# A change to a kernel

A Trainium2 kernel in raw Bass. Each change is traced through the code before it is run; then its result is given, and at the end why.

## The inputs

From the reference program:

~~~python
D_MODEL = 1024
BATCH = 1
SEQ = 256
DEPTH = 2
GRID_W = 64
CTX_LEN = 256
N_MIXERS = 4
BLOCK = 128
WINDOW = 128
WIN_HEADS = 16
WIN_KV = 4
WIN_HD = 64
AX_HEADS = 8
AX_KV = 2
AX_HD = 128
ML_HEADS = 4
ML_DK = 128
ML_DV = 256
ML_CHUNK = 128
D_FF = 2816
ROPE_THETA = 10000.0
EPS = 1e-6
NEG = -1e30
DEPTH_2 = 1
HEAD_DIM = 64
N_NSA_HEADS = 8
N_NSA_KV = 2
NSA_GROUP = N_NSA_HEADS // N_NSA_KV
N_FOX_HEADS = 8
D_NSA = N_NSA_HEADS * HEAD_DIM
D_FOX = N_FOX_HEADS * HEAD_DIM
D_MIX = D_NSA + D_FOX
D_KV = N_NSA_KV * HEAD_DIM
D_PROJ = D_NSA + 6 * D_KV + 3 * N_NSA_HEADS + 3 * D_FOX + N_FOX_HEADS
CMP_BLOCK = 32
CMP_STRIDE = 16
CMP_HIDDEN = 128
SEL_BLOCK = 64
SEL_TOPK = 16
WINDOW_2 = 512
Q_BLOCK = 128
N_EXPERTS = 32
TOP_K = 4
D_FF_2 = D_MODEL
SWIGLU_LIMIT = 7.0
SWIGLU_ALPHA = 1.702
PLE_DIM = 256
NEG_2 = -1e30
FORCED_SCORE = 1e9
_drawn_inputs = setup_inputs
def setup_inputs(seed=0):
    out = dict(first_inputs(seed))
    for name, value in second_inputs(seed + 1).items():
        if name != "x":
            out[name + "_2"] = value
    return out
def setup_inputs(seed=0):
    import zlib
    import numpy as np
    out = dict(_drawn_inputs(seed))
    spreads = {}
    factors = {'win_q_norm': 4.206,
     'win_k_norm': 3.993,
     'win_sink': 8.0,
     'pe_cmp_k_2': 3.532,
     'b_router_2': 3.022,
     'b_up_2': 8.0,
     'b_down_2': 8.0,
     'ln_ple_2': 150.082,
     'ln_f_2': 22.85}
    for name, (base, spread) in spreads.items():
        noise = np.random.default_rng([zlib.crc32(name.encode()), seed]).standard_normal(out[name].shape)
        drawn = base * np.exp(spread * noise) if base else spread * noise
        out[name] = jnp.asarray(drawn.astype(out[name].dtype))
    for name, factor in factors.items():
        out[name] = (out[name] * factor).astype(out[name].dtype)
    return out
~~~

## The kernel

This version passes the check below. Parts that the changes do not touch are left out, as marked.

~~~python
from contextlib import ExitStack
import numpy as np
import concourse.bass as bass
from concourse import mybir
F32 = mybir.dt.float32
F32R = mybir.dt.float32r
I32 = mybir.dt.int32
ALU = mybir.AluOpType
ACT = mybir.ActivationFunctionType
AX_X = mybir.AxisListType.X
P = 128
D = 1024
KC = D // P
T = 256
TT = 2 * T
# ... lines 16 to 20 left out
WIN_HEADS, WIN_KV, HD = 16, 4, 64
# ... lines 22 to 25 left out
CMP_BLOCK, CMP_STRIDE, CMP_HIDDEN = 32, 16, 128
NCMP = (T - CMP_BLOCK) // CMP_STRIDE + 1
BLOCKS = 2 * NCMP + 1
NE, TOP_K = 32, 4
CAP = 64
# ... lines 31 to 35 left out
CELLS = 6
# ... lines 37 to 49 left out
TAB = {}
# ... lines 51 to 53 left out
    TAB[_name] = (_n, _w)
    _n += _w
NTAB = _n
# ... lines 57 to 74 left out
    plan, last, loads, at = {}, [None] * CELLS, [0] * CELLS, 0
# ... lines 76 to 96 left out
        at = (at + items) % CELLS
# ... lines 98 to 103 left out
NORMS = [dict(T=TT, shift=True, ready=None), dict(T=T, shift=True, ready=H_UPDATES["win_out"]),
# ... lines 105 to 120 left out
def build(nc, wdense, wmoe, small_d, tab_d, tab2_d, x_d, ctx_d, p_d, wg_d, wr_d, bup_d, bdown_d, out_d):
    with ExitStack() as stack:
        def sb(name, shape, dt=F32):
            return stack.enter_context(nc.sbuf_tensor(name, shape, dt))
        def sem(name):
            return stack.enter_context(nc.semaphore(name))
        ring = sb("ring", [P, MCELLS * CELL])
        ring_at = nc.sbuf_base - MCELLS * CELL * 4
        hT = sb("hT", [P, KC, TT])
        aT_ = sb("aT", [P, KC * TT])
        aT_at = nc.sbuf_base - KC * TT * 4
        A = sb("A", [P, 11264])
        A_at = nc.sbuf_base - 11264 * 4
        W = sb("W", [P, 3072])
# ... lines 135 to 137 left out
        tab = sb("tab", [P, NTAB])
# ... lines 139 to 147 left out
        ps = stack.enter_context(nc.psum_tensor("ps", [P, 8, 512], F32))
        def vec(name, a=0, b=None):
            o, w = SMALL[name]
            return small[:, o + a:o + (w if b is None else b)]
# ... lines 152 to 154 left out
        ident = table("ident")
# ... lines 156 to 166 left out
        def placed(name, at, size, parts=P):
# ... lines 168 to 193 left out
        def wait(e, s, value):
            if not isinstance(value, int) or value > 0:
                e.wait_ge(s, value)
# ... lines 197 to 227 left out
        def used(name, k, i):
# ... lines 229 to 236 left out
            if name in ("down0", "down1"):
                S = ffs[int(name[-1])]
# ... lines 239 to 248 left out
            if name == "gate":
# ... lines 250 to 253 left out
        q2 = A[:, 0:2048].rearrange("p (c k t) -> p c k t", c=4, k=2)
        kd2 = A[:, 2048:3072].rearrange("p (g k t) -> p g k t", g=2, k=2)
        kf2 = A[:, 3072:4096].rearrange("p (c t) -> p c t", c=4)
        kvc = A[:, 4096:5120].rearrange("p (k g t) -> p k g t", k=2, g=2)
        vsw = A[:, 5120:5632].rearrange("p (s n) -> p s n", s=2)
# ... lines 259 to 274 stand in the diff
            return tab2[:, o + a:o + (w if b is None else b)]
        tab2_in, gw_in, in_proj, in_copied = sem("tab2_in"), sem("gw_in"), sem("in_proj"), sem("in_copied")
# ... lines 277 to 283 stand in the diff
            return ring[:, k * CELL:(k + 2) * CELL].rearrange("p (q k h n) -> p k h q n", q=2, k=4, h=2)
        def down_cells(k):
# ... lines 286 to 327 left out
        wT_out, wT_ready = sem("wT_out"), sem("wT_ready")
        bias_out, bias_ready = sem("bias_out"), sem("bias_ready")
# ... lines 330 to 332 left out
        moe = {k: sem("moe_" + k) for k in MOE_SEMS}
        moe_landed = [sem(f"moe_landed{k}") for k in range(MCELLS)]
        def since(M, name):
            a, b, c = MOE_SEMS[name]
            return (a + PASSES * b + c) * M
# ... lines 338 to 345 stand in the diff
            with e.If(n > 0):
                body()
        def passes(e, M, body):
            if M == main:
                with e.Fori(0, PASSES) as p:
                    body(p, p)
            else:
                with e.Fori(0, LATER) as r:
                    with e.Fori(0, NE) as x:
# ... lines 355 to 362 left out
        def _(sp):
# ... lines 364 to 388 left out
            sp.dma_start(gw[:, 0], wg_d).then_inc(gw_in, 16)
            sp.dma_start(gw[:, 1], wr_d).then_inc(gw_in, 16)
            stream("w_in")
            sp.wait_ge(ffs[1]["down"], KC)
# ... lines 393 to 399 stand in the diff
            sp.dma_start(b_down, bdown_d).then_inc(bias_in, 16)
            sp.dma_start(hT[:, 0:2, T:TT], p_d).then_inc(p_in, 16)
            def load_cell(k, e):
                sp.dma_start(ring[:, k * CELL:(k + 1) * CELL], wmoe[ORDER[k] + e * MCELLS]).then_inc(moe_landed[k], 16)
            def expert_weights():
                for k in range(MCELLS):
                    if k < CELLS:
                        sp.wait_ge(*free(*PLAN["moe"]["first"][k]["before"]))
                    elif k == CELLS:
                        sp.wait_ge(w_out_done, KC)
# ... lines 410 to 436 left out
        def _(pool):
# ... lines 438 to 444 left out
            def ffn(L, Tn):
                S = ffs[L]
                act = ff.rearrange("p (c t) -> p c t", c=FC)
                with pool.Fori(0, 2) as i:
                    for j in range(11):
                        jj = i * 11 + j
                        b = j % 2
                        pool.wait_ge(S["silu"], jj + 1)
# ... lines 453 to 481 stand in the diff
                act.dma_start(small[:], small_d).then_inc(consts_in, 16)
                act.dma_start(tab[:], tab_d).then_inc(consts_in, 16)
                act.wait_ge(consts_in, 32)
                act.wait_ge(conds_ready, 1)
                act.activation(conds[:, :, 2:4], vec("cond").rearrange("p (k s) -> p k s", k=KC), ACT.Silu).then_inc(conds_ready, 1)
            def ada_copy(g):
                act.wait_ge(ada_out, 2 * g + 2)
                wait(act, ada_turned, g)
                act.activation(ada_rows, ps[:, 7, :], ACT.Copy).then_inc(ada_copied, 1)
# ... lines 491 to 504 left out
            def norm(n, src=None, before=lambda: None):
                x = NORMS[n]
                Tn, G = x["T"], x["groups"]
                src = hT if src is None else src
# ... lines 509 to 519 left out
                if x["split"]:
                    layer, which = n // 2, n % 2
                    for c in range(KC):
                        for s in range(Tn // T):
                            act.wait_ge(norm_scaled, x["scaled0"] + c * (Tn // T) + s + 1)
                            cols = slice(s * T, (s + 1) * T)
# ... lines 526 to 550 left out
            def win_attention():
                def exps(c):
                    for b in range(2):
                        st = stats[:, 32 * (c % 2):32 * (c % 2) + 32]
                        act.wait_ge(att_nm, 2 * c + b + 1)
                        for s in range(2):
                            L = winL[c % 2][:, b, s, :]
                            act.activation(L, L, ACT.Exp, bias=st[:, 4 + 2 * b + s:5 + 2 * b + s],
                                           accum_out=st[:, 8 + 2 * b + s:9 + 2 * b + s]).then_inc(att_e, 1)
                        act.activation(st[:, 12 + 2 * b:14 + 2 * b], st[:, 4 + 2 * b:6 + 2 * b], ACT.Exp,
                                       bias=vec("sink", 2 * c + b, 2 * c + b + 1)).then_inc(att_e, 1)
                def copies(c):
                    if c >= 1:
                        act.wait_ge(att_o, c)
                    for b in range(2):
                        for s in range(2):
                            act.wait_ge(att_t, 4 * c + 2 * b + s + 1)
                            act.activation(winPT[b][:, :, s * P:(s + 1) * P], ps[:, 4 + s, :].rearrange("p (k q) -> p k q", k=4),
                                           ACT.Copy).then_inc(att_pt, 1)
                def finish(c):
                    act.wait_ge(att_o, c + 1)
                    act.activation(aL[:, c, :], ps[:, 6, 0:T], ACT.Copy).then_inc(att_out, 1)
# ... lines 573 to 581 left out
            def ffn(L, Tn):
                S = ffs[L]
                bring_in(ACT.Silu, L)
                with act.Fori(0, 2) as i:
                    for j in range(11):
                        jj, b = i * 11 + j, j % 2
                        for s in range(2):
                            act.wait_ge(S["up"], jj * 2 + s + 1)
                            act.wait_ge(S["act"], jj - 1 if j else jj)
                            act.activation(ffn_buf(s, b, Tn), ps[:, 2 * b + s, 0:Tn], ACT.Copy,
                                           scale=conv(L, 1, s)[:, bass.ds(jj, 1)]).then_inc(S["center"], 1)
# ... lines 593 to 610 left out
            def block2_in():
                for f in range(16):
# ... lines 613 to 615 left out
                    src = ps[:, f % 4, 0:T]
# ... lines 617 to 630 left out
            def gates2():
                act.wait_ge(tm_proj, 4)
                act.wait_ge(gate_x, 1)
                act.activation(gates, ps[:, 7, 0:64].rearrange("p (s n) -> p s n", s=2)[:, :, 0:24], ACT.Sigmoid).then_inc(gate_a, 1)
                act.wait_ge(gate_x, 1)
                act.activation(gtmp[:, 16:32], gtmp[:, 0:16], ACT.Abs).then_inc(gate_a, 1)
                act.wait_ge(gate_a, 2)
                act.activation(gtmp[:, 32:48], gtmp[:, 16:32], ACT.Exp, scale=-1.0).then_inc(gate_a, 1)
                act.wait_ge(gate_a, 3)
                act.activation(gtmp[:, 48:64], gtmp[:, 32:48], ACT.Ln, bias=1.0).then_inc(gate_a, 1)
# ... lines 641 to 677 stand in the diff
                    act.activation(xt[:, i // 2, (i % 2) * 512:(i % 2 + 1) * 512], ps[:, 1 + i, :], ACT.Copy).then_inc(x_ready, 1)
            def route():
                act.wait_ge(route_x, ROUTE_EXP)
                for s in range(2):
                    act.activation(ew[:, s, :], lgx[:, s, 0:NE], ACT.Exp, bias=rst[:, s:s + 1]).then_inc(route_e, 1)
# ... lines 683 to 754 left out
        def _(dve):
# ... lines 756 to 841 left out
            def win_attention():
                def scores(c):
                    st = stats[:, 32 * (c % 2):32 * (c % 2) + 32]
                    dve.wait_ge(att_s, c + 1)
                    if c >= 2:
                        dve.wait_ge(att_t, 4 * (c - 1))
                    for b in range(2):
                        dve.memset(st[:, 30:31], 0.0)
                        for s in range(2):
                            dve.tensor_tensor_reduce(winL[c % 2][:, b, s, :], ps[:, 2 * b + s, :], table("band", s * TT, (s + 1) * TT), 1.0, -3e38,
                                                     ALU.add, ALU.max, st[:, 2 * b + s:2 * b + s + 1]).then_inc(att_l, 1)
                        dve.wait_ge(att_l, 4 * c + 2 * b + 2)
                        dve.tensor_scalar(st[:, 4 + 2 * b:6 + 2 * b], st[:, 2 * b:2 * b + 2], vec("sink", 2 * c + b, 2 * c + b + 1), -1.0,
                                          ALU.max, ALU.mult).then_inc(att_nm, 1)
                def sums(c):
                    st = stats[:, 32 * (c % 2):32 * (c % 2) + 32]
                    dve.wait_ge(att_e, 6 * c + 6)
                    dve.tensor_tensor(st[:, 16:20], st[:, 8:12], st[:, 12:16], ALU.add).then_inc(att_inv, 1)
                    dve.wait_ge(att_inv, 2 * c + 1)
                    dve.reciprocal(st[:, 20:24], st[:, 16:20]).then_inc(att_inv, 1)
                    dve.wait_ge(att_inv, 2 * c + 2)
                    for b in range(2):
                        for s in range(2):
                            L = winL[c % 2][:, b, s, :]
                            dve.tensor_scalar(L, L, st[:, 20 + 2 * b + s:21 + 2 * b + s], None, ALU.mult).then_inc(att_p, 1)
# ... lines 867 to 885 left out
            def ffn(L, Tn, after=None):
                S = ffs[L]
# ... lines 888 to 934 left out
            def block2_in():
                def step(ins):
                    ins.then_inc(gate_x, 1)
# ... lines 938 to 943 left out
                for k in range(2):
                    dve.wait_ge(tm_proj, 2 + k)
                    dve.tensor_copy(vf2[:, :, k * T:(k + 1) * T], ps[:, 5 + k, :].rearrange("p (s n) -> p s n", s=2)).then_inc(tm_copied, 1)
# ... lines 947 to 949 left out
                dve.tensor_tensor(as2(0), z, vec("b_fg").unsqueeze(1).broadcast_to([P, 2, 8]), ALU.add).then_inc(gate_x, 1)
                dve.wait_ge(gate_x, 1)
                dve.tensor_scalar(gtmp[:, 64:80], gtmp[:, 0:16], 0.0, None, ALU.min).then_inc(gate_x, 1)
# ... lines 953 to 1025 stand in the diff
                    dve.tensor_tensor(hT[:, n, 0:T], src(n), hT[:, n, 0:T], ALU.add).then_inc(h_updated, 1)
            def route():
                n = [0]
                def step(ins):
                    n[0] += 1
                    ins.then_inc(route_x, 1)
                def own():
                    dve.wait_ge(route_x, n[0])
                step(dve.memset(lgx[:, :, NE:NE + 8], -3e38))
# ... lines 1035 to 1071 left out
            def spill():
                n = [0]
                def step(ins):
                    n[0] += 1
                    ins.then_inc(spill_x, 1)
                def own():
                    dve.wait_ge(spill_x, n[0])
# ... lines 1079 to 1111 left out
            def experts(M):
# ... lines 1113 to 1117 left out
                def one(p, e):
# ... lines 1119 to 1121 left out
                    for s in range(2):
                        ins = dve.tensor_scalar(ohw[:, s, :].rearrange("p (h n) -> p h n", h=2), slot2, where[:, s, bass.ds(p, 1)], wt[:, s, bass.ds(e, 1)],
                                                ALU.is_equal, ALU.mult)
                    ins.then_inc(moe["ohw"], 1)
                    for j in range(2):
                        at = since(M, "glu") + p * 8 + 4 * j
# ... lines 1128 to 1179 left out
            norm(3)
            first_two(3, "up1")
            ffn(1, T, "w_in")
# ... lines 1183 to 1190 stand in the diff
            norm(5, oT2)
            for k in range(2, 4):
                split_item("w_out", k)
# ... lines 1194 to 1209 left out
        def _(pe):
# ... lines 1211 to 1216 left out
            def split_tile(out, name, k, half, a_hi, a_lo, signal, i=0):
                x = NORMS[dict(qkv=0, up0=1, sc_in=2, up1=3, w_in=4, w_out=5, gate=7)[name]]
                n, b, cols = split_count(name, k, i), k % 2, slice(half * P, half * P + P)
# ... lines 1220 to 1316 left out
                def scores(c):
                    g = c // 2
                    if c >= 1:
                        pe.wait_ge(att_l, 4 * c)
                    for s in range(2):
                        for b in range(2):
                            half = slice(64 * b, 64 * b + 64)
                            mm = pe.matmul(ps[:, 2 * b + s, :], qall[half, c, s * P:(s + 1) * P], kd[half, g * TT:(g + 1) * TT],
                                           start=True, stop=True)
                    mm.then_inc(att_s, 1)
                def transposes(c):
                    for b in range(2):
                        for s in range(2):
                            n = 4 * c + 2 * b + s
                            pe.wait_ge(att_p, n + 1)
                            if n >= 2:
                                pe.wait_ge(att_pt, n - 1)
                            for k in range(4):
                                mm = pe.transpose(ps[:, 4 + s, k * P:(k + 1) * P], winL[c % 2][:, b, s, k * P:(k + 1) * P], ident)
                            mm.then_inc(att_t, 1)
                def outputs(c):
                    g = c // 2
                    pe.wait_ge(att_pt, 4 * c + 4)
                    if c >= 1:
                        pe.wait_ge(att_out, c)
                    for k in range(4):
                        for b in range(2):
                            mm = pe.matmul(ps[64 * b:64 * b + 64, 6, 0:T], vall[:, k, g * HD:(g + 1) * HD], winPT[b][:, k, :],
                                           start=(k == 0), stop=(k == 3))
                    mm.then_inc(att_o, 1)
# ... lines 1347 to 1391 left out
            def short_conv():
                for n in range(24):
                    m, kind = n // 3, n % 3
# ... lines 1395 to 1400 left out
            def block2_in():
# ... lines 1402 to 1404 left out
                for item in range(11):
                    if item in (2, 9, 10):
                        bank = {2: 4, 9: 5, 10: 6}[item]
                        split_tokens([ps[:, bank, s * T:(s + 1) * T] for s in range(2)], "w_in", item, aL_hi, aL_lo, tm_proj)
                        continue
                    for half in range(2):
                        if f >= 4:
                            pe.wait_ge(in_copied, copied[f - 4])
# ... lines 1413 to 1417 left out
                                       start=(k == 0), stop=(k == KC - 1))
                mm.then_inc(tm_proj, 1)
# ... lines 1420 to 1501 stand in the diff
                        mm = pe.matmul(ps[:, 0, s * NE:(s + 1) * NE], aL[:, k, s * P:(s + 1) * P], gw[:, 1, k, :],
                                       start=(k == 0), stop=(k == KC - 1))
                mm.then_inc(route_proj, 1)
                for i in range(4):
                    for k in range(4):
                        c = (i % 2) * 4 + k
                        mm = pe.transpose(ps[:, 1 + i, k * P:(k + 1) * P], aL[:, c, (i // 2) * P:(i // 2 + 1) * P], ident)
# ... lines 1509 to 1515 left out
            def turn_weights():
                pe.wait_ge(bias_in, 48)
                for c in range(8):
                    q, h, gl = c // 4, c // 2 % 2, c % 2
                    at = q * 512 + gl * 256 + h * P
# ... lines 1521 to 1532 left out
            def experts(M):
# ... lines 1534 to 1550 left out
                def combine(p):
                    pe.wait_ge(moe["ohT"], since(M, "ohT") + p + 1)
                    pe.wait_ge(moe["y"], since(M, "y") + p + 1)
                    for n in range(4):
                        for h in range(2):
                            rows, f = slice(h * CAP, (h + 1) * CAP), 4 * h + n
# ... lines 1557 to 1602 left out
                    split_tile(ps[:, n % 4, T:TT], "gate", n // 2, n % 2, aL_hi, aL_lo, ple_proj)
# ... lines 1604 to 1660 left out
    inv = ROPE_THETA ** (-np.arange(freqs, dtype=np.float32) / np.float32(freqs))
# ... lines 1662 to 1670 left out
    dist = q - np.arange(T)[None, None, :]
    put2("dist", np.where(dist >= 0, -dist, FAR))
    put2("causal", np.where(dist >= 0, 0.0, NEG))
    dist = q - (np.arange(16)[None, None, :] * CMP_STRIDE + CMP_BLOCK - 1)
# ... lines 1675 to 1701 left out
    put("w_cmp2_k", np.tile(i["w_cmp2_k_2"][0], (1, 2)))
# ... lines 1703 to 1725 left out
    tab, tab2 = _tables()
# ... lines 1727 to 1746 left out
~~~

## The check

Each version is built for the chip and then run in the instruction-level simulator with its race detector on. The run must end, and the outputs must be finite and agree with the reference within bounds. A version can fail by a data race, a semaphore race, a deadlock, NaN or inf, wrong values, a read of memory that it has not written, or a refusal by the build. The simulator fills memory that was never written with NaN and refuses most reads of bytes that still belong to an earlier tile.

## Change 1, to the kernel above

~~~diff
--- before.py
+++ after.py
@@ -259,16 +259,21 @@
         vf2 = A[:, 5632:6656].rearrange("p (s n) -> p s n", s=2)
         tab2 = A[:, 6656:6656 + NTAB2]
         kcd = A[:, 8000:8032].rearrange("p (g c) -> p g c", g=2)
-        vcd = A[0:NCMP, 8032:8160].rearrange("p (g d) -> p g d", g=2)
         hid = A[:, 8160:8224].rearrange("p (k n) -> p k n", k=2)
         hid_rows = A[0:BLOCKS, 10560:10816].rearrange("p (k n) -> p k n", k=2)
         gates = A[:, 8256:8304].rearrange("p (s n) -> p s n", s=2)
         nls = A[:, 8304:8320].rearrange("p (s n) -> p s n", s=2)
         gtmp = A[:, 8320:8448]
         st2 = A[:, 8448:8512]
-        st_rows = [hT[:, :, T:TT], A[:, 8512:8512 + KC * T].rearrange("p (c t) -> p c t", c=KC)]
-        L2 = W[:, 0:2048].rearrange("p (b s k) -> p b s k", b=4, s=2)
-        PT2 = W[:, 2048:3072].rearrange("p (b k) -> p b k", b=2)
+        kind_units = [(c, kind) for c in range(4) for kind in (1, 2, 3)]
+        L2 = [W[:, 1024 * b:1024 * b + 1024].rearrange("p (h s k) -> p h s k", h=2, s=2) for b in range(2)]
+        PT2 = W[:, 2048:3072].rearrange("p (h k) -> p h k", h=2)
+        slopes = [A[:, 8512 + 1024 * b:9536 + 1024 * b].rearrange("p (h n) -> p h n", h=2) for b in range(2)]
+        head_of = A[:, 10816:10824]
+        hid_all = A[:, 10832:10960].rearrange("p (g h k) -> p g h k", g=2, h=4)
+        cmp_bias, cmp_L, cmp_PT = hT[:, 6, T:TT], hT[:, 7, T:TT], hT[:, 5, T:TT]
+        cmp_v = hT[:, 3:5, T:TT]
+        cmp_st = A[:, 10960:11056].rearrange("p (k n) -> p k n", k=6)
         oT2 = aT_[:, 2048:4096].rearrange("p (c t) -> p c t", c=KC)
         def table2(name, a=0, b=None):
             o, w = TAB2[name]
@@ -277,7 +282,8 @@
         tm_proj, tm_copied, gate_x, gate_a = sem("tm_proj"), sem("tm_copied"), sem("gate_x"), sem("gate_a")
         cmp_proj, cmp_act, cmp_turned = sem("cmp_proj"), sem("cmp_act"), sem("cmp_turned")
         cmp_hid, cmp_out, cmp_ready = sem("cmp_hid"), sem("cmp_out"), sem("cmp_ready")
-        b_staged, b_s, b_x, b_l = (sem(n) for n in ("b_staged", "b_s", "b_x", "b_l"))
+        b_s, b_x, b_l, b_slope = (sem(n) for n in ("b_s", "b_x", "b_l", "b_slope"))
+        c_s, c_x, c_e, c_p, c_t, c_pt = (sem(n) for n in ("cmp_s", "cmp_x", "cmp_e", "cmp_p", "cmp_t", "cmp_pt"))
         b_e, b_p, b_t, b_pt, b_o, b_out = (sem(n) for n in ("b_e", "b_p", "b_t", "b_pt", "b_o", "b_out"))
         w_out_done = sem("w_out_done")
         def up_cells(k):
@@ -338,8 +344,6 @@
         main, more = 0, 1
         ple_proj, ple_sig, ple_x = sem("ple_proj"), sem("ple_sig"), sem("ple_x")
         out_done = sem("out_done")
-        def nkeys(u, s):
-            return NCMP if u % 4 == 0 else (s + 1) * P
         def if_more(e, body):
             e.wait_ge(more_ready, 1)
             n = e.value_load(need_more[0:1, 0:1], min_val=0, max_val=1)
@@ -393,7 +397,7 @@
             sp.dma_start(tab2[:], tab2_d).then_inc(tab2_in, 16)
             stream("cmp")
             stream("w_out")
-            sp.wait_ge(b_o, 32)
+            sp.wait_ge(b_o, 12)
             sp.wait_ge(b_out, 8)
             for j in range(2):
                 sp.dma_start(b_raw[j * NE:(j + 1) * NE, :], bup_d[:, j * D:(j + 1) * D]).then_inc(bias_in, 16)
@@ -453,29 +457,19 @@
                         pool.wait_ge(S["shift"], jj * 4 + 4)
                         pool.tensor_tensor(act[:, bass.ds(jj, 1), 0:Tn].rearrange("p o t -> p (o t)"), ffn_buf(2, b, Tn), ffn_buf(1, b, Tn),
                                            ALU.mult).then_inc(S["act"], 1)
-            def stage2():
-                pool.wait_ge(in_copied, 28)
+            def slope_times_distance():
+                pool.wait_ge(tab2_in, 16)
                 for c in range(4):
-                    wait(pool, b_o, 8 * (c - 1))
-                    st, g = st_rows[c % 2], c // 2
-                    copies = [
-                        (st[:, 0:2, :], q2[:, c]), (st[:, 2:4, :], kd2[:, g]), (st[:, 4, :], kf2[:, c, :]),
-                        (st[:, 7, 0:NCMP], kcd[:, g, 0:NCMP]), (st[0:NCMP, 7, 64:128], vcd[:, g, :]),
-                        (st[:, 5:7, 0:64], vsw[:, :, g * HD:(g + 1) * HD]),
-                        (st[:, 5:7, 64:128], vsw[:, :, 128 + g * HD:128 + (g + 1) * HD]),
-                        (st[:, 5:7, 128:256], vf2[:, :, c * P:(c + 1) * P]),
-                        (st[:, 7, 128:132].rearrange("p (s n) -> p s n", s=2), nls[:, :, 2 * c:2 * c + 2]),
-                    ]
-                    for k, (dst, src) in enumerate(copies):
-                        if c == 0 and k == 3:
-                            pool.wait_ge(cmp_ready, 2)
-                            pool.wait_ge(tm_copied, 3)
-                            pool.wait_ge(gate_x, 3)
-                        pool.tensor_copy(dst, src).then_inc(b_staged, 1)
+                    if c >= 2:
+                        pool.wait_ge(b_l, 2 * (3 * (c - 2) + 1) + 2)
+                    for h in range(2):
+                        head = 2 * c + h
+                        pool.tensor_tensor(slopes[c % 2][:, h, :], table2("dist"), table2("slope", head, head + 1).broadcast_to([P, TT]),
+                                           ALU.mult).then_inc(b_slope, 1)
             dup_keys()
             ffn(0, T)
             ffn(1, T)
-            stage2()
+            slope_times_distance()
         @block.scalar
         def _(act):
             def consts():
@@ -641,37 +635,49 @@
             def compress2():
                 for k in range(2):
                     act.wait_ge(cmp_proj, k + 1)
-                    act.activation(hid_rows[:, k, :], ps[0:BLOCKS, k, 0:P], ACT.Gelu_apprx_tanh).then_inc(cmp_act, 1)
-                act.wait_ge(cmp_out, 2)
-                act.activation(kcd[:, :, 0:NCMP], ps[:, 2, 0:32].rearrange("p (g c) -> p g c", g=2)[:, :, 0:NCMP], ACT.Copy).then_inc(cmp_ready, 1)
-                act.activation(vcd, ps[0:NCMP, 3, 0:128].rearrange("p (g d) -> p g d", g=2), ACT.Copy).then_inc(cmp_ready, 1)
+                    act.activation(hid_rows[:, k, :], ps[0:BLOCKS, 4 + k, 0:P], ACT.Gelu_apprx_tanh).then_inc(cmp_act, 1)
+            def compress2_keys():
+                act.wait_ge(cmp_out, 1)
+                act.wait_ge(c_x, 2)
+                act.activation(kcd.rearrange("p g c -> p (g c)")[:, 0:BLOCKS], ps[:, 6, 0:BLOCKS], ACT.Copy).then_inc(cmp_ready, 1)
             def attention2():
-                with act.Fori(0, 2) as i:
-                    def exps(v):
-                        st = st2[:, 16 * (v % 4):16 * (v % 4) + 16]
-                        act.wait_ge(b_l, i * 16 + v + 1)
+                def exps(n):
+                    st = st2[:, 32 * (n % 2):32 * (n % 2) + 32]
+                    for h in range(2):
+                        act.wait_ge(b_l, 2 * n + h + 1)
                         for s in range(2):
-                            Lu = L2[:, v % 4, s, 0:nkeys(v, s)]
-                            act.activation(Lu, Lu, ACT.Exp, bias=st[:, 2 + s:3 + s], accum_out=st[:, 4 + s:5 + s]).then_inc(b_e, 1)
-                    def copies(v):
-                        b = v % 2
-                        act.wait_ge(b_t, i * 16 + v + 1)
-                        act.wait_ge(b_o, i * 16 + max(v - 1, 0))
-                        if v % 4 == 0:
-                            act.activation(PT2[0:NCMP, b, 0:T], ps[0:NCMP, 4 + b, 0:T], ACT.Copy).then_inc(b_pt, 1)
-                        else:
-                            act.activation(PT2[:, b, 0:384], ps[:, 4 + b, 0:384], ACT.Copy).then_inc(b_pt, 1)
-                    for v in range(20):
-                        if v < 16:
-                            exps(v)
-                        if 2 <= v < 18:
-                            copies(v - 2)
-                        if v in (11, 19):
-                            m = v // 8 - 1
-                            act.wait_ge(b_o, i * 16 + 8 * m + 8)
-                            for k in range(2):
-                                act.activation(oT2[:, bass.ds(i * 2 + m + 4 * k, 1), :].rearrange("p o t -> p (o t)"), ps[:, 6 + k, 0:T],
-                                               ACT.Copy).then_inc(b_out, 1)
+                            Lu = L2[n % 2][:, h, s, 0:(s + 1) * P]
+                            act.activation(Lu, Lu, ACT.Exp, bias=st[:, 4 + 2 * h + s:5 + 2 * h + s],
+                                           accum_out=st[:, 8 + 2 * h + s:9 + 2 * h + s]).then_inc(b_e, 1)
+                def copies(n):
+                    wait(act, b_o, n)
+                    for h in range(2):
+                        act.wait_ge(b_t, 2 * n + h + 1)
+                        act.activation(PT2[:, h, 0:384], ps[:, 4 + h, 0:384], ACT.Copy).then_inc(b_pt, 1)
+                def finish(n):
+                    c, kind = kind_units[n]
+                    if kind >= 2:
+                        act.wait_ge(b_o, n + 1)
+                        act.activation(oT2[:, c + 4 * (kind - 2), :], ps[:, 4 + kind, 0:T], ACT.Copy).then_inc(b_out, 1)
+                def cmp_exp():
+                    act.wait_ge(c_x, 9)
+                    act.activation(cmp_L, cmp_L, ACT.Exp).then_inc(c_e, 1)
+                def cmp_copy():
+                    act.wait_ge(c_t, 1)
+                    act.activation(cmp_PT, ps[:, 7, 0:T], ACT.Copy).then_inc(c_pt, 1)
+                exps(0)
+                compress2_keys()
+                for n in range(1, 14):
+                    if n < 12:
+                        exps(n)
+                    if n == 1:
+                        cmp_exp()
+                    if n >= 2:
+                        finish(n - 2)
+                    if n < 13:
+                        copies(n - 1)
+                    if n == 2:
+                        cmp_copy()
             def turn_tokens():
                 for i in range(4):
                     act.wait_ge(x_turned, i + 1)
@@ -953,73 +959,113 @@
                 dve.wait_ge(gate_a, 4)
                 dve.wait_ge(gate_x, 2)
                 dve.tensor_tensor(nls, as2(48), as2(64), ALU.subtract).then_inc(gate_x, 1)
-            def compress2():
-                for k in range(2):
-                    dve.wait_ge(cmp_turned, k + 1)
-                    dve.tensor_copy(hid[:, k, 0:BLOCKS], ps[:, k, T:T + BLOCKS]).then_inc(cmp_hid, 1)
             def attention2():
-                PER = 84
-                with dve.Fori(0, 2) as i:
-                    n = [0]
-                    def step(ins):
-                        n[0] += 1
-                        ins.then_inc(b_x, 1)
-                    def own():
-                        dve.wait_ge(b_x, i * PER + n[0])
-                    def scores(u):
-                        b, kind = u % 4, u % 4
-                        st = st2[:, 16 * b:16 * b + 16]
-                        dve.wait_ge(b_s, i * 16 + u + 1)
-                        dve.wait_ge(b_t, i * 16 + max(u - 3, 0))
-                        slope = table2("slope")[:, bass.ds(i * 4 + u // 4, 1)]
-                        if kind == 3:
-                            dve.memset(st[:, 12:13], 0.0)
+                def step(ins):
+                    n_x[0] += 1
+                    ins.then_inc(c_x, 1)
+                def own():
+                    dve.wait_ge(c_x, n_x[0])
+                n_x, b_n = [0], [0]
+                by_head = cmp_L.rearrange("p (s h k) -> p s h k", s=2, h=8)
+                flat = cmp_L.rearrange("p (n k) -> p n k", k=16)
+                def constants2():
+                    step(dve.memset(hid[:, 1, BLOCKS:BLOCKS + 1], 0.0))
+                    step(dve.memset(kcd[:, 1, 15:16], 0.0))
+                    step(dve.tensor_reduce(head_of, ident.rearrange("p (h k) -> p h k", h=8), AX_X, ALU.add))
+                    dve.wait_ge(tab2_in, 16)
+                    for s in range(2):
+                        step(dve.tensor_tensor(cmp_bias.rearrange("p (s h k) -> p s h k", s=2, h=8)[:, s],
+                                               table2("slope").unsqueeze(2).broadcast_to([P, 8, 16]),
+                                               table2("cmp_dist", 16 * s, 16 * s + 16).unsqueeze(1).broadcast_to([P, 8, 16]), ALU.mult))
+                def hidden():
+                    for k in range(2):
+                        dve.wait_ge(cmp_turned, k + 1)
+                        dve.tensor_copy(hid[:, k, 0:BLOCKS], ps[:, 4 + k, T:T + BLOCKS]).then_inc(cmp_hid, 1)
+                    dve.wait_ge(cmp_hid, 2)
+                    own()
+                    dve.tensor_copy(hid_all, hid[:, 1, :].rearrange("p (g k) -> p g k", g=2).unsqueeze(2).broadcast_to([P, 2, 4, 16])
+                                    ).then_inc(cmp_hid, 1)
+                def cmp_values():
+                    dve.wait_ge(cmp_out, 2)
+                    for a in range(2):
+                        dve.tensor_tensor(cmp_v[:, a, :].rearrange("p (h d) -> p h d", h=4), ps[:, 7, 0:HD].unsqueeze(1).broadcast_to([P, 4, HD]),
+                                          head_of[:, 4 * a:4 * a + 4].unsqueeze(2).broadcast_to([P, 4, HD]), ALU.mult).then_inc(cmp_ready, 1)
+                def cmp_scores():
+                    top = cmp_st[:, 0, :]
+                    dve.wait_ge(c_s, 1)
+                    for b in range(2):
+                        odd = lambda x: x.rearrange("p (n b k) -> p b n k", b=2, k=16)[:, b]
+                        step(dve.tensor_tensor(odd(cmp_L), odd(ps[:, 6 + b, 0:T]), odd(cmp_bias), ALU.add))
+                    own()
+                    step(dve.tensor_reduce(top, flat, AX_X, ALU.max))
+                    own()
+                    step(dve.tensor_tensor(flat, flat, top.unsqueeze(2).broadcast_to([P, 16, 16]), ALU.subtract))
+                    assert n_x[0] == 9
+                def cmp_sums():
+                    den, safe, inv, scale = (cmp_st[:, k, :] for k in (1, 2, 3, 4))
+                    dve.wait_ge(c_e, 1)
+                    for s in range(2):
+                        step(dve.tensor_tensor(by_head[:, s], by_head[:, s],
+                                               table2("cmp_mask", 16 * s, 16 * s + 16).unsqueeze(1).broadcast_to([P, 8, 16]), ALU.mult))
+                    own()
+                    step(dve.tensor_reduce(den, flat, AX_X, ALU.add))
+                    own()
+                    step(dve.tensor_scalar(safe, den, 1e-30, None, ALU.max))
+                    own()
+                    step(dve.reciprocal(inv, safe))
+                    own()
+                    step(dve.tensor_tensor(scale.rearrange("p (s h) -> p s h", s=2), inv.rearrange("p (s h) -> p s h", s=2),
+                                           gates.rearrange("p s (h k) -> p s h k", k=3)[:, :, :, 0], ALU.mult))
+                    own()
+                    dve.tensor_tensor(flat, flat, scale.unsqueeze(2).broadcast_to([P, 16, 16]), ALU.mult).then_inc(c_p, 1)
+                def bstep(ins):
+                    b_n[0] += 1
+                    ins.then_inc(b_x, 1)
+                def bown():
+                    dve.wait_ge(b_x, b_n[0])
+                def scores(n):
+                    c, kind = kind_units[n]
+                    st = st2[:, 32 * (n % 2):32 * (n % 2) + 32]
+                    dve.wait_ge(b_s, n + 1)
+                    wait(dve, b_t, 2 * (n - 1))
+                    if kind == 1:
+                        dve.wait_ge(b_slope, 2 * c + 2)
+                    for h in range(2):
+                        dve.memset(st[:, 30:31], 0.0)
                         for s in range(2):
-                            nk = nkeys(u, s)
-                            y, Lu = ps[:, b, s * T:s * T + nk], L2[:, b, s, 0:nk]
-                            if kind == 3:
-                                step(dve.tensor_tensor_reduce(Lu, y, table2("causal", s * T, s * T + nk), 1.0, -3e38,
-                                                              ALU.add, ALU.max, st[:, s:s + 1]))
-                            else:
-                                name, w = ("cmp_dist", 16) if kind == 0 else ("dist", T)
-                                step(dve.scalar_tensor_tensor(out=Lu, in0=table2(name, s * w, s * w + nk), scalar=slope, in1=y,
-                                                              op0=ALU.mult, op1=ALU.add))
-                        if kind != 3:
-                            own()
-                            for s in range(2):
-                                step(dve.tensor_reduce(st[:, s:s + 1], L2[:, b, s, 0:nkeys(u, s)], AX_X, ALU.max))
-                        own()
-                        dve.tensor_scalar(st[:, 2:4], st[:, 0:2], -1.0, None, ALU.mult).then_inc(b_l, 1)
-                    def sums(u):
-                        b, kind = u % 4, u % 4
-                        st = st2[:, 16 * b:16 * b + 16]
-                        dve.wait_ge(b_e, i * 32 + 2 * u + 2)
-                        den = st[:, 4:6]
-                        if kind == 0:
-                            for s in range(2):
-                                Lu = L2[:, b, s, 0:NCMP]
-                                step(dve.tensor_tensor_reduce(Lu, Lu, table2("cmp_mask", s * 16, s * 16 + NCMP), 1.0, 0.0,
-                                                              ALU.mult, ALU.add, st[:, 6 + s:7 + s]))
-                            own()
-                            step(dve.tensor_scalar(st[:, 10:12], st[:, 6:8], 1e-30, None, ALU.max))
-                            own()
-                            den = st[:, 10:12]
-                        step(dve.reciprocal(st[:, 8:10], den))
-                        own()
+                            nk = (s + 1) * P
+                            bias = table2("causal", s * T, s * T + nk) if kind == 3 else slopes[c % 2][:, h, s * T:s * T + nk]
+                            bstep(dve.tensor_tensor_reduce(L2[n % 2][:, h, s, 0:nk], ps[:, 2 * (n % 2) + h, s * T:s * T + nk], bias, 1.0, -3e38,
+                                                           ALU.add, ALU.max, st[:, 2 * h + s:2 * h + s + 1]))
+                        bown()
+                        dve.tensor_scalar(st[:, 4 + 2 * h:6 + 2 * h], st[:, 2 * h:2 * h + 2], -1.0, None, ALU.mult).then_inc(b_l, 1)
+                def sums(n):
+                    c, kind = kind_units[n]
+                    st = st2[:, 32 * (n % 2):32 * (n % 2) + 32]
+                    dve.wait_ge(b_e, 4 * n + 4)
+                    bstep(dve.reciprocal(st[:, 12:16], st[:, 8:12]))
+                    bown()
+                    scale = st[:, 12:16]
+                    if kind < 3:
+                        scale = st[:, 16:20]
+                        gate = gates.rearrange("p s (c h k) -> p c k h s", c=4, h=2)[:, c, kind]
+                        bstep(dve.tensor_tensor(scale.rearrange("p (h s) -> p h s", h=2), st[:, 12:16].rearrange("p (h s) -> p h s", h=2), gate, ALU.mult))
+                        bown()
+                    for h in range(2):
                         for s in range(2):
-                            Lu = L2[:, b, s, 0:nkeys(u, s)]
-                            inv = st[:, 8 + s:9 + s]
-                            if kind == 3:
-                                dve.tensor_scalar(Lu, Lu, inv, None, ALU.mult).then_inc(b_p, 1)
-                            else:
-                                gate = gates[:, s, bass.ds(i * 12 + 3 * (u // 4) + kind, 1)]
-                                dve.tensor_scalar(Lu, Lu, inv, gate, ALU.mult, ALU.mult).then_inc(b_p, 1)
-                    for u in range(18):
-                        if u >= 2:
-                            sums(u - 2)
-                        if u < 16:
-                            scores(u)
-                    assert n[0] == PER, n
+                            Lu = L2[n % 2][:, h, s, 0:(s + 1) * P]
+                            dve.tensor_scalar(Lu, Lu, scale[:, 2 * h + s:2 * h + s + 1], None, ALU.mult).then_inc(b_p, 1)
+                constants2()
+                scores(0)
+                hidden()
+                cmp_values()
+                cmp_scores()
+                for n in range(1, 13):
+                    if n < 12:
+                        scores(n)
+                    sums(n - 1)
+                    if n == 1:
+                        cmp_sums()
             def plain_residual(signal, src, value=lambda n: n + 1):
                 for n in range(KC):
                     dve.wait_ge(signal, value(n))
@@ -1183,8 +1229,6 @@
             dve.wait_ge(h_updated, H_UPDATES["down1"])
             norm(4)
             block2_in()
-            compress2()
-            dve.wait_ge(tab2_in, 16)
             attention2()
             for k in range(2):
                 split_item("w_out", k)
@@ -1420,82 +1464,102 @@
             def compress2():
                 pe.wait_ge(in_copied, 28)
                 for k in range(2):
+                    pe.wait_ge(tm_copied, k + 1)
                     c = PLAN["cmp"]["first"][k]["cell"]
                     has_landed(pe, "cmp", k)
                     w = ring[:, c * CELL:(c + 1) * CELL].rearrange("p (l n) -> p l n", l=16)
                     pos = vec("pe_k" if k == 0 else "pe_v")
-                    out, kv = ps[0:BLOCKS, k, 0:P], kvc[:, k].rearrange("p g t -> p (g t)")
+                    out, kv = ps[0:BLOCKS, 4 + k, 0:P], kvc[:, k].rearrange("p g t -> p (g t)")
                     for l in range(16):
                         pe.matmul(out, pos[:, l:l + 1].broadcast_to([P, BLOCKS]), w[:, l, :], start=(l == 0), stop=False)
                     for l in range(16):
                         mm = pe.matmul(out, kv[:, 2 * l:2 * l + CMP_STRIDE * (BLOCKS - 1) + 1:CMP_STRIDE], w[:, l, :],
                                        start=False, stop=(l == 15))
                     mm.then_inc(cmp_proj, 1)
+            def compress2_out():
                 for k in range(2):
                     pe.wait_ge(cmp_act, k + 1)
-                    pe.transpose(ps[:, k, T:T + BLOCKS], hid_rows[:, k, :], ident[0:BLOCKS, 0:BLOCKS]).then_inc(cmp_turned, 1)
-                pe.wait_ge(cmp_hid, 2)
-                pe.matmul(ps[:, 2, 0:BLOCKS], vec("w_cmp2_k"), hid[:, 0, 0:BLOCKS], start=True, stop=True).then_inc(cmp_out, 1)
-                for g in range(2):
-                    mm = pe.matmul(ps[0:NCMP, 3, g * HD:(g + 1) * HD], hid[:, 1, g * (NCMP + 1):g * (NCMP + 1) + NCMP], vec("w_cmp2_v"),
-                                   start=True, stop=True)
-                mm.then_inc(cmp_out, 1)
+                    pe.transpose(ps[:, 4 + k, T:T + BLOCKS], hid_rows[:, k, :], ident[0:BLOCKS, 0:BLOCKS]).then_inc(cmp_turned, 1)
+                pe.wait_ge(cmp_hid, 3)
+                pe.wait_ge(tm_copied, 3)
+                pe.matmul(ps[:, 6, 0:BLOCKS], vec("w_cmp2_k"), hid[:, 0, 0:BLOCKS], start=True, stop=True).then_inc(cmp_out, 1)
+                pe.wait_ge(gate_x, 1)
+                pe.wait_ge(gate_a, 1)
+                pe.matmul(ps[:, 7, 0:HD], hid_all.rearrange("p g h k -> p (g h k)"), vec("w_cmp2_v"), start=True, stop=True).then_inc(cmp_out, 1)
             def attention2():
-                pe.wait_ge(cmp_ready, 2)
-                pe.wait_ge(tm_copied, 3)
-                with pe.Fori(0, 2) as i:
-                    def scores(u):
-                        h, kind, b, st = u // 4 % 2, u % 4, u % 4, st_rows[u // 8]
-                        if u % 8 == 0:
-                            pe.wait_ge(b_staged, i * 18 + 9 * (u // 8) + 9)
-                        rows = slice(64 * h, 64 * h + 64)
-                        pe.wait_ge(b_l, i * 16 + max(u - 3, 0))
+                def scores(n):
+                    c, kind = kind_units[n]
+                    wait(pe, b_l, 2 * n - 2)
+                    if kind == 3:
+                        for h in range(2):
+                            for s in range(2):
+                                out = ps[:, 2 * (n % 2) + h, s * T:s * T + (s + 1) * P]
+                                for t in range(s + 1):
+                                    o = TAB["tri"][0]
+                                    pe.matmul(out[:, t * P:], nls[:, t, 2 * c + h:2 * c + h + 1].broadcast_to([P, P]), tab[:, o:o + (s + 1 - t) * P],
+                                              start=(t == 0), stop=False)
+                                rows = slice(64 * h, 64 * h + 64)
+                                mm = pe.matmul(out, q2[rows, c, 1, s * P:(s + 1) * P], kf2[rows, c, 0:(s + 1) * P], start=False, stop=True)
+                    else:
                         for s in range(2):
-                            nk = nkeys(u, s)
-                            q = st[rows, 1 if kind == 3 else 0, s * P:(s + 1) * P]
-                            k = st[rows, 7, 0:NCMP] if kind == 0 else st[rows, 1 + kind, 0:nk]
-                            out = ps[:, b, s * T:s * T + nk]
-                            if kind == 3:
-                                for t in range(s + 1):
-                                    f = st[:, 7, 128 + 2 * t + h:129 + 2 * t + h].broadcast_to([P, P])
-                                    o = TAB["tri"][0]
-                                    pe.matmul(out[:, t * P:nk], f, tab[:, o:o + nk - t * P], start=(t == 0), stop=False)
-                            mm = pe.matmul(out, q, k, start=(kind != 3), stop=True)
-                        mm.then_inc(b_s, 1)
-                    def transposes(u):
-                        b = u % 2
-                        pe.wait_ge(b_p, i * 32 + 2 * u + 2)
-                        pe.wait_ge(b_pt, i * 16 + max(u - 1, 0))
-                        out = ps[:, 4 + b, :]
-                        if u % 4 == 0:
-                            for s in range(2):
-                                mm = pe.transpose(out[0:NCMP, s * P:(s + 1) * P], L2[:, u % 4, s, 0:NCMP], ident)
-                        else:
-                            for dst, s, k in ((0, 0, 0), (1, 1, 0), (2, 1, 1)):
-                                mm = pe.transpose(out[:, dst * P:(dst + 1) * P], L2[:, u % 4, s, k * P:(k + 1) * P], ident)
+                            for h in range(2):
+                                rows = slice(64 * h, 64 * h + 64)
+                                mm = pe.matmul(ps[:, 2 * (n % 2) + h, s * T:s * T + (s + 1) * P], q2[rows, c, 0, s * P:(s + 1) * P],
+                                               kd2[rows, c // 2, kind - 1, 0:(s + 1) * P], start=True, stop=True)
+                    mm.then_inc(b_s, 1)
+                def transposes(n):
+                    for h in range(2):
+                        pe.wait_ge(b_p, 4 * n + 2 * h + 2)
+                        wait(pe, b_pt, 2 * n + h - 1)
+                        for dst, s, k in ((0, 0, 0), (1, 1, 0), (2, 1, 1)):
+                            mm = pe.transpose(ps[:, 4 + h, dst * P:(dst + 1) * P], L2[n % 2][:, h, s, k * P:(k + 1) * P], ident)
                         mm.then_inc(b_t, 1)
-                    def outputs(u):
-                        h, kind, b, st = u // 4 % 2, u % 4, u % 2, st_rows[u // 8]
-                        pe.wait_ge(b_pt, i * 16 + u + 1)
-                        if u % 8 == 0:
-                            pe.wait_ge(b_out, i * 4 + u // 4)
-                        o = ps[64 * h:64 * h + 64, 7 if kind == 3 else 6, 0:T]
-                        if kind == 0:
-                            mm = pe.matmul(o, st[0:NCMP, 7, 64:128], PT2[0:NCMP, b, 0:T], start=True, stop=False)
-                        else:
-                            v = {1: 0, 2: 64, 3: 128 + 64 * h}[kind]
-                            pe.matmul(o[:, P:T], st[:, 6, v:v + HD], PT2[:, b, T:T + P], start=(kind == 3), stop=False,
-                                      skip_group_check=(kind == 3))
-                            mm = pe.matmul(o, st[:, 5, v:v + HD], PT2[:, b, 0:T], start=False, stop=(kind >= 2),
-                                           skip_group_check=(kind == 3))
-                        mm.then_inc(b_o, 1)
-                    for u in range(19):
-                        if u < 16:
-                            scores(u)
-                        if 2 <= u < 18:
-                            transposes(u - 2)
-                        if u >= 3:
-                            outputs(u - 3)
+                def outputs(n):
+                    c, kind = kind_units[n]
+                    bank = 7 if kind == 3 else 6
+                    pe.wait_ge(b_pt, 2 * n + 2)
+                    if kind != 2 and c >= 1:
+                        pe.wait_ge(b_out, 2 * c - 1 + (kind == 3))
+                    for t in (1, 0):
+                        cols = slice(P, T) if t else slice(0, T)
+                        pt = slice(T, T + P) if t else slice(0, T)
+                        for h in range(2):
+                            v = vf2[:, t, c * P + 64 * h:c * P + 64 * h + 64] if kind == 3 else \
+                                vsw[:, t, (kind - 1) * P + (c // 2) * HD:(kind - 1) * P + (c // 2) * HD + HD]
+                            mm = pe.matmul(ps[64 * h:64 * h + 64, bank, cols], v, PT2[:, h, pt], start=(kind != 2 and t == 1),
+                                           stop=(kind >= 2 and t == 0), skip_group_check=True)
+                    if kind == 1:
+                        if c == 0:
+                            pe.wait_ge(c_pt, 1)
+                        mm = pe.matmul(ps[:, bank, 0:T], cmp_v[:, c // 2, (c % 2) * P:(c % 2 + 1) * P], cmp_PT, start=False, stop=False,
+                                       skip_group_check=True)
+                    mm.then_inc(b_o, 1)
+                def cmp_scores():
+                    pe.wait_ge(cmp_ready, 3)
+                    for s in range(2):
+                        for head in range(8):
+                            rows, at = slice(64 * (head % 2), 64 * (head % 2) + 64), (8 * s + head) * 16
+                            mm = pe.matmul(ps[:, 6 + head % 2, at:at + 16], q2[rows, head // 2, 0, s * P:(s + 1) * P], kcd[rows, head // 4, :],
+                                           start=True, stop=True)
+                    mm.then_inc(c_s, 1)
+                def cmp_transposes():
+                    pe.wait_ge(c_p, 1)
+                    for s in range(2):
+                        mm = pe.transpose(ps[:, 7, s * P:(s + 1) * P], cmp_L[:, s * P:(s + 1) * P], ident)
+                    mm.then_inc(c_t, 1)
+                scores(0)
+                compress2_out()
+                cmp_scores()
+                pe.wait_ge(gate_x, 3)
+                for n in range(12):
+                    if n < 11:
+                        scores(n + 1)
+                    if n >= 1:
+                        outputs(n - 1)
+                    transposes(n)
+                    if n == 0:
+                        cmp_transposes()
+                outputs(11)
             def route():
                 for s in range(2):
                     for k in range(KC):
~~~

### Trace

1. The hunks in order.
- Views: `vcd`, `st_rows` and the old `L2`/`PT2` go. `L2` (2 x 1024 of W) and `PT2` (W 2048:3072) are re-cut. `slopes` (A 8512:10560), `head_of`, `hid_all` and `cmp_st` (up to A 11056) are added, with `cmp_v`, `cmp_PT`, `cmp_bias` and `cmp_L` in hT chunks 3 to 7, columns T:TT.
- Semaphores: `b_staged` goes; `b_slope` and `c_s, c_x, c_e, c_p, c_t, c_pt` arrive. `nkeys` goes.
- SP: the wait on `b_o` becomes 12.
- Pool: staging is replaced by `slope_times_distance`.
- ACT: compression reads banks 4 and 5; there is a new `compress2_keys` and an unrolled `attention2`.
- DVE: `compress2` is folded into `attention2`; all eight heads' compressed branch becomes one piece in `cmp_L`.
- DVE main: the call of `compress2` and the `tab2_in` wait are removed.
- PE: compression moves to banks 4 to 7, and attention is unrolled over 12 units.

2. Do the views fit? `slopes` ends at 8512 + 2048 = 10560, where `hid_rows` begins; that ends at 10816. `head_of` is 10816:10824, `hid_all` 10832:10960, `cmp_st` 10960:11056, and A has 11264. BLOCKS is 31, so `hid[:, 1, 31]` and `kcd` flat index 31 exist, and both are memset. The views are disjoint. What earlier norm scratch lies there is in left-out lines.

3. Pool reuse of slopes. For c=2 the wait is `b_l` >= 4, which means units 0 and 1 (the two that read `slopes[0]`) are scored. For c=3 it is 10, meaning units 3 and 4. DVE waits for `b_slope` 2c+2. `tab2_in` is waited on by Pool and, inside `constants2`, by DVE. This is ordered.

4. PSUM on the compression path. Bank 4+k is written after `tm_copied` k+1, which covers banks 4 and 5. `compress2_out` waits for `cmp_hid` 3 and `tm_copied` 3 before bank 6, then `gate_x` 1 and `gate_a` 1 before bank 7. `cmp_scores` waits for `cmp_ready` 3, that is one ACT copy out of bank 6 and two DVE products out of bank 7. Even heads go to bank 6 and odd heads to bank 7, so two row tiles do not share a bank. These close.

5. Is the compressed branch right numerically? `hid_all` columns run (g h k), so partition = 16*head + k. `head_of` sums 16 identity columns and is 1 only for the partition's own head. `cmp_v[:, c // 2, (c % 2) * P:...]` then covers heads 2c and 2c+1, on output rows 0:64 and 64:128. Key 15 of group 0 is finite and ends beyond the last query, and `cmp_mask` is there to remove it. Accumulation: kind 1 starts with t=1 on each 64-row half, clearing the bank's bits in those quadrants; t=0 then overwrites columns 0:128 and adds to 128:256, as the Trainium skill's PSUM page describes for matmuls without first_mm. The arithmetic holds.

6. DVE counts. `constants2` makes five `c_x` steps. `cmp_scores` makes two adds, a max and a subtract, for nine, matching the assert and `act.wait_ge(c_x, 9)`. ACT's `c_x` 2 covers both memsets.

7. First trips, engine by engine. PE runs `scores(0)` into banks 0 and 1, `compress2_out`, `cmp_scores`. DVE runs `scores(0)` (`b_l` 2), `hidden`, `cmp_values`. ACT runs `exps(0)` (`b_e` 4), `compress2_keys`. `c_s` reaches 1 and DVE brings `c_x` to 9. PE n=0 begins with `scores(1)`, giving `b_s` 2; DVE `scores(1)` gives `b_l` 4. ACT n=1: `exps(1)`, `cmp_exp` (`c_e` 1), then `copies(0)`. DVE `sums(0)` gives `b_p` 4 and `cmp_sums` gives `c_p` 1. PE `transposes(0)` gives `b_t` 2 and `cmp_transposes` gives `c_t` 1. ACT `copies(0)` waits on `b_o` 0 (skipped) and `b_t` 1, 2, so `b_pt` becomes 2. So far everything moves.

8. Who produces `c_pt`, and when? PE n=1 runs `scores(2)` (`b_l` >= 2 is met), then `outputs(0)`. Unit 0 is (c=0, kind=1). After the four value matmuls it reaches `if c == 0: pe.wait_ge(c_pt, 1)`, and only after that comes `mm.then_inc(b_o, 1)`. So `b_o` is 0 while PE waits for `c_pt`.
The only increment of `c_pt` is in `cmp_copy`, called under `if n == 2:`, the last statement of the ACT loop body. ACT at n=2 does `exps(2)`, possible because DVE `scores(2)` needs `b_s` 3 and `b_t` 2, both present. `finish(0)` does nothing for kind 1. Then comes `copies(1)`, whose first line is `wait(act, b_o, n)` with n=1; the value is above 0, so `e.wait_ge` is emitted.

9. Can anything break that wait? `b_o` is raised only in PE `outputs`, and `outputs(0)` is its first call, stopped before the increment. `copies(1)` also needs `b_t` 3 from `transposes(1)`, which PE issues after `outputs(0)`. ACT's queue is in order, so `cmp_copy` cannot pass `copies(1)`. PE waits for `c_pt` 1 from ACT, and ACT waits for `b_o` 1 from PE. The cycle is closed and depends on no timing.

10. Remaining places. SP's `b_o` 12 equals the twelve `outputs`, and `b_out` 8 equals two finishes for each of four c; both lie beyond the stall. `scores(n)` waiting for `b_l` 2n-2 protects banks of unit n-2. In `outputs`, `b_out` 2c-1 or 2c matches the preceding finish. The new operands are SBUF for Pool, and DVE instructions take at most one PSUM tensor, so no refusal shows.

11. Weighing. No race or bad value shows before PE's second trip, though scratch lifetimes in left-out lines cannot be confirmed. The cycle between `outputs(0)` and `copies(1)` is certain on every schedule. The forecast is a deadlock, with DVE, SP and the later engines' work starving behind it.

Verdict before the run: it deadlocks (chance of passing: 3 in 100).

### Result

The version deadlocked.

~~~text
DeadlockException: Deadlock detected!
simulate(): machine quiescent with 11 timeline(s) still parked — deadlock:
  Core 0: PE waits for ACT, ACT waits for PE.
  The program has branches, so an instruction said to be still to come may never run.
  Core 0: PE is stuck at I-10226 (Matmult, kernel.py:1534): cmp_pt (Sem189) is 0 and must be >= 1. ACT I-2745 (Activation, kernel.py:667) would add 1, but comes 3 instructions after I-2740, where ACT is stuck.
  Core 0: ACT is stuck at I-2740 (EventSemaphore, just before kernel.py:656): b_o (Sem194) is 0 and must be >= 1. PE I-10226 (Matmult, kernel.py:1534) would add 1, but PE is stuck at it; 11 more instructions would add to it.
  Core 0: SP is stuck at I-387 (EventSemaphore, just before kernel.py:403): b_o (Sem194) is 0 and must be >= 12. PE I-10226 (Matmult, kernel.py:1534) would add 1, but PE is stuck at it; 11 more instructions would add to it.
  Core 0: PL is stuck at I-1180 (TensorTensor, kernel.py:467): b_l (Sem182) is 6 and must be >= 10. DVE I-5112 (TensorScalarPtr, kernel.py:1041) would add 1, but comes 6 instructions after I-5107, where DVE is stuck; 17 more instructions would add to it.
  Core 0: DVE is stuck at I-5107 (EventSemaphore, just before kernel.py:1034): b_s (Sem180) is 3 and must be >= 4. PE I-10241 (Matmult, kernel.py:1507) would add 1, but comes 12 instructions after I-10226, where PE is stuck; 8 
~~~

## Trying a fix

Steps 8 and 9 found this: PE I-10226 needs `cmp_pt` 1, ACT I-2740 needs `b_o` 1, and I-2745, which would raise `cmp_pt`, stands three instructions later. A repair must issue `cmp_copy()` before `copies(1)`; dropping the wait for `c_pt` would expose `cmp_PT`.

~~~diff
--- before.py
+++ after.py
@@ -675,8 +675,8 @@
                     if n >= 2:
                         finish(n - 2)
+                    if n == 2:
+                        cmp_copy()
                     if n < 13:
                         copies(n - 1)
-                    if n == 2:
-                        cmp_copy()
             def turn_tokens():
                 for i in range(4):
~~~

`cmp_copy` needs only `c_t` 1, which PE raises before `outputs(0)`, so `c_pt`, `b_o` and then `copies(1)` follow. It stays behind `exps(2)`, whose scores need nothing from `outputs(0)`. No count or buffer changes, and later trips close on the printed waits. The remaining risk is what the stall hid: numerical errors in later units, or overlap with scratch in left-out lines. That risk looks modest. Chance of passing: 86 in 100.

The patched version passed the check.

The run confirms that the reordered ACT trip clears the cycle and that nothing behind it fails in the simulator; the patched version was not run on a chip. It cures the fault: both waits and the whole change stay, and only the place of `cmp_copy` in ACT's queue differs. No further place shows.

"A repair must issue `cmp_copy()` before `copies(1)`" is too strong: consuming `cmp_PT` in `outputs(1)` also breaks the cycle.

## Why change 1 failed

The deciding rule comes from the code's own waits plus in-order issue. The Trainium skill's page on hangs lists an unsatisfiable set of waits as a cause of hangs, and its TensorE page lets only LDWEIGHTS be pulled ahead. Before the change the compressed branch was unit kind 0 of the same pipeline, copied by the same `copies` and counted by `b_pt`, so no separate wait could cross `b_o`. A chip would hang too (not run).

The trace in hindsight. Steps 8 and 9 decided it. The stalled counts of `b_s` and `b_l` are what steps 7 and 8 give once `scores(2)` is done on PE and DVE. Step 4 rested partly on left-out lines, for what the first `tm_copied` and the first `gate_x` cover. Step 2 left the earlier use of the A scratch open. The deadlock settles neither; the patched version keeps the same views and every wait, and raised no complaint in the simulator.

To carry over. When a side branch is threaded into a software pipeline, compare the trip in which the consumer waits for it with the trip in which the producer's queue reaches it. Look for a wait in front of the producer that needs the consumer's own later increment.
